# A change to a kernel

A Trainium2 kernel in Tile for eight cores. Each change is traced through the code before it is run; then its result is given, and at the end why.

## The inputs

From the reference program:

~~~python
D_MODEL = 1024
BATCH = 1
SEQ = 256
DEPTH = 2
CHUNK = 64
Q_BLOCK = 128
D_FF = 2816
NORM_EPS = 1e-6
A_HEADS = 4
A_QK_DIM = 64
A_V_DIM = 2 * A_QK_DIM
A_WIDTH = A_HEADS * A_V_DIM
A_COLS = 3 * A_WIDTH
B_HEAD_DIM = 64
B_WIDTH = D_MODEL - A_WIDTH
B_HEADS = B_WIDTH // B_HEAD_DIM
B_DECAY_RANK = 64
B_A_RANK = 64
B_GATE_RANK = 128
B_VRES_RANK = 32
B_LN_EPS = 64e-5
B_COLS = 3 * B_WIDTH + B_DECAY_RANK + B_A_RANK + B_GATE_RANK
B_SPLITS = [B_WIDTH, 2 * B_WIDTH, 3 * B_WIDTH, 3 * B_WIDTH + B_DECAY_RANK,
            3 * B_WIDTH + B_DECAY_RANK + B_A_RANK]
EVEN_IN = A_COLS + B_COLS
C_HEADS = 4
C_QK_DIM = D_MODEL // C_HEADS
C_V_DIM = 2 * C_QK_DIM
C_QK_WIDTH = C_HEADS * C_QK_DIM
C_V_WIDTH = C_HEADS * C_V_DIM
ODD_IN = 2 * C_QK_WIDTH + 2 * C_V_WIDTH
N_EVEN = (DEPTH + 1) // 2
N_ODD = DEPTH // 2
kernel_name = 'hybrid_diffattn_rwkv7_retention_macaron'
~~~

The reference program's inputs, by name, type and shape, before any split over the cores:

~~~text
x: bfloat16 [1, 256, 1024]
norms: bfloat16 [2, 6, 1024]
ffn_wgu: bfloat16 [2, 2, 1024, 5632]
ffn_wd: bfloat16 [2, 2, 2816, 1024]
even_w_in: bfloat16 [1, 1024, 3328]
even_w_out: bfloat16 [1, 1024, 1024]
diff_lam: bfloat16 [1, 4, 64]
diff_subln: bfloat16 [1, 128]
rwkv_mu: bfloat16 [1, 1792]
rwkv_vec: bfloat16 [1, 7, 512]
rwkv_w_up: bfloat16 [1, 64, 512]
rwkv_a_up: bfloat16 [1, 64, 512]
rwkv_g_up: bfloat16 [1, 128, 512]
rwkv_v0: bfloat16 [0, 512]
rwkv_v_down: bfloat16 [0, 512, 32]
rwkv_v_up: bfloat16 [0, 32, 512]
odd_w_in: bfloat16 [1, 1024, 6144]
odd_w_out: bfloat16 [1, 2048, 1024]
~~~

## The kernel

This version passes the check below. Parts that the changes do not touch are left out, as marked.

~~~python
import math
import numpy as np
import ml_dtypes
import concourse.bass as bass
import concourse.tile as tile
from concourse import mybir
BF = mybir.dt.bfloat16
F32 = mybir.dt.float32
I32 = mybir.dt.int32
A = mybir.AluOpType
AF = mybir.ActivationFunctionType
NR = 8
SEQ = 256
D = 1024
T = 128
KT = 8
# ... lines 17 to 29 left out
def _shared_consts():
    p = np.arange(128)
    ident = np.eye(128, dtype=np.float32)
    ones = np.full((128, 128), 1.0 / 1024, np.float32)
    blk64 = (p[:, None] // 64 == p[None, :] // 64).astype(np.float32)
    cent = ident - blk64 / 64
    strict_u = (p[:, None] < p[None, :]).astype(np.float32)
    incl_u = (p[:, None] <= p[None, :]).astype(np.float32)
    strict_l = strict_u.T
    blk16 = (p[:, None] // 16 == p[None, :] // 16).astype(np.float32)
    parts = [ident, ones, cent, strict_u, incl_u, ones * 2, strict_u * blk16, strict_l * blk16]
# ... lines 41 to 47 stand in the diff
    for c in range(NR):
# ... lines 49 to 63 stand in the diff
    def add(self, gen, ready):
        self.streams.append([gen, ready, None])
    def run(self):
        while self.streams:
            best = None
# ... lines 69 to 78 left out
            try:
                r = next(s[0])
# ... lines 81 to 83 left out
            if r[0] == "stop":
                self.events.setdefault("stopped", []).append(s)
                self.streams.remove(s)
            elif r[0] == "wait":
                s[2] = r[1]
            elif r[0] == "set":
                self.events[r[1]] = s[1] + r[2]
            elif r[0] == "spawn":
                self.add(r[1], s[1])
# ... lines 93 to 97 left out
class K:
    def __init__(self, tc, ins, outs):
        self.tc, self.nc, self.ins, self.outs = tc, tc.nc, ins, outs
    def wt(self, H, shape, dt, tag, bufs=1):
        return self.work.tile(shape, dt, tag=f"{tag}{H}", name=f"{tag}{H}", bufs=bufs)
    def pmm(self, H, dt=F32):
        return self.ps.tile([128, 512 if dt is F32 else 1024], dt, tag=f"mm{H}", name=f"mm{H}", bufs=2)
    def pst(self, H, dt=F32):
        return self.ps.tile([128, 512 if dt is F32 else 1024], dt, tag=f"st{H}", name=f"st{H}", bufs=1)
    def pat(self, H, dt=F32):
        return self.ps.tile([128, 512 if dt is F32 else 1024], dt, tag="at", name="at", bufs=1)
    def rsq(self, H, src, parts, n, eps, tag):
        nc = self.nc
        ln = self.wt(H, [128, n], F32, tag + "l")[0:parts, :]
        out = self.wt(H, [128, n], F32, tag + "o")[0:parts, :]
        if eps is None:
            nc.scalar.activation(ln, src, AF.Ln)
        else:
            nc.scalar.activation(ln, src, AF.Ln, bias=eps[0:parts, :])
        nc.scalar.activation(out, ln, AF.Exp, scale=-0.5)
        return out
    def sig_of(self, out, e):
        self.nc.scalar.activation(e, e, AF.Ln, bias=self.one1[0:e.shape[0], :])
        self.nc.scalar.activation(out, e, AF.Exp, scale=-1.0)
    def wdma(self, out, in_):
        i = self.nc.sync.dma_start(out=out, in_=in_)
        if self.paced is not None:
            if len(self.paced) >= 3:
                self.tc.add_manual_dep(
                    i.ins, self.paced[-3].ins.name,
                    mybir.DependencyInfo(mybir.DependencyClass.Sync, mybir.DependencyReason.DATA),
                    reason="pace weight loads")
            self.paced.append(i)
# ... lines 131 to 137 stand in the diff
        xo = C.tile([32, D], BF, name="xo")
        nc.sync.dma_start(out=xa[0][:], in_=ins["x"][0, 0:128, :])
        nc.scalar.dma_start(out=sc[:, 0:512], in_=shared[:, 0:512])
        nc.scalar.dma_start(out=nrow[:], in_=ins["norms"].rearrange("l i (k p) -> (l i k) p", p=128))
        nc.scalar.dma_start(out=xa[1][:], in_=ins["x"][0, 128:256, :])
        pid = nc.sync.partition_id()
        h = pid // 2
        m = pid % 2
        self.wgu, self.wd = {}, {}
        self.paced = None
        def ffn_gu(l, i, split):
            wg = W.tile([128, KT, 2 * FF], BF, tag="wgu", name=f"wgu{l}{i}", bufs=2)
            src = ins["ffn_wgu"]
            for k0 in range(0, KT, split):
                s = src[l, i, k0 * 128:(k0 + split) * 128, :].rearrange("(k p) (g c) -> p k g c", p=128, g=2)
                for g in range(2):
                    self.wdma(out=wg[:, k0:k0 + split, g * FF:(g + 1) * FF],
                                      in_=s[:, :, g, bass.ds(pid * FF, FF)])
            self.wgu[l, i] = wg
        def ffn_d(l, i):
            wd = W.tile([128, 3, D], BF, tag="wd", name=f"wd{l}{i}", bufs=2)
            s = ins["ffn_wd"]
            for j in range(2):
                self.wdma(out=wd[:, j, :], in_=s[l, i, j * 128:(j + 1) * 128, :])
            self.wdma(out=wd[0:96, 2, :], in_=s[l, i, 256:352, :])
            self.wd[l, i] = wd
        ffn_gu(0, 0, 2)
        for H in range(2):
            self.wdma(out=xo[16 * H:16 * H + 16, :], in_=ins["x"][0, bass.ds(pid * 16 + 128 * H, 16), :])
        ffn_d(0, 0)
        prow = C.tile([32, 128], BF, name="prow")
# ... lines 169 to 171 left out
        two = lambda ap, n: ap.unsqueeze(1).to_broadcast([n, 2, 64])
        for i in range(3):
            self.wdma(out=prow[i:i + 1, :].rearrange("o (a c) -> o a c", a=2),
                      in_=two(mu[0:1, bass.ds(512 * i + pid * 64, 64)], 1))
        self.wdma(out=prow[3:5, :], in_=mu[0:1, 1536:1792].rearrange("o (a c) -> (o a) c", a=2))
        self.wdma(out=prow[5:12, :].rearrange("o (a c) -> o a c", a=2), in_=two(ins["rwkv_vec"][0, :, :], 7))
        self.wdma(out=prow[12:13, 0:64], in_=ins["diff_subln"][0:1, bass.ds(m * 64, 64)])
        wup = C.tile([64, 64], BF, name="wup")
        aup = C.tile([128, 64], BF, name="aup")
        gup = C.tile([128, 64], BF, name="gup")
        self.wdma(out=wup[:], in_=ins["rwkv_w_up"][0])
# ... lines 183 to 192 stand in the diff
        self.paced = []
        self.wdma(out=sc[:, 512:1408], in_=shared[:, 512:1408])
        self.xin, self.xo, self.sc = xa, xo, sc
        self.ident = sc[:, 0:128]
        self.ones = sc[:, 128:256]
        self.cent = sc[:, 256:384]
        self.su_iu = sc[:, 384:640]
        self.su_sl16 = sc[:, 768:1024]
        self.off16 = sc[:, 1024:1152]
# ... lines 202 to 206 left out
        cols = [(576, None, 256), (448, 2048 + pid * 64, 64), (384, 1536 + pid * 64, 64), (512, 2560 + pid * 64, 64),
                (0, h * 128, 128), (128, 512 + h * 128, 128), (256, 1024 + pid * 64, 64),
                (320, 1024 + h * 128 + (1 - m) * 64, 64)]
        for dst, off, n in cols:
            s = src[0, :, 3072:3328] if off is None else src[0, :, bass.ds(off, n)]
            self.wdma(out=we[:, :, dst:dst + n], in_=s.rearrange("(k p) c -> p k c", p=128))
        self.we = we
        woe = W.tile([128, D], BF, name="woe")
        self.wdma(out=woe[0:64, :], in_=ins["even_w_out"][0, bass.ds(pid * 64, 64), :])
        self.wdma(out=woe[64:128, :], in_=ins["even_w_out"][0, bass.ds(512 + pid * 64, 64), :])
        self.woe = woe
        ffn_gu(0, 1, 2)
        ffn_d(0, 1)
        ffn_gu(1, 0, 2)
        ffn_d(1, 0)
# ... lines 222 to 227 stand in the diff
            self.wdma(out=wo[:, :, dst:dst + 256],
                              in_=src[0, :, bass.ds(off, 256)].rearrange("(k p) c -> p k c", p=128))
        self.wo = wo
        ffn_gu(1, 1, 2)
        ffn_d(1, 1)
    def prep_small(self):
        nc, C, W = self.nc, self.cp, self.work
        pt = self.pst(0, BF)
        nc.tensor.transpose(pt[:, 0:96], self.nrow[:], self.ident[0:96, 0:96])
        g = C.tile([128, 2, 6, KT], F32, name="g")
# ... lines 238 to 241 left out
    def prep_x(self):
        nc, C = self.nc, self.cp
        ptx = self.pst(1, BF)
        for k in range(KT):
            nc.tensor.transpose(ptx[:, k * 32:(k + 1) * 32], self.xo[:, k * 128:(k + 1) * 128], self.ident[0:32, 0:32])
        self.x, self.x2 = [], []
        for H in range(2):
            x = C.tile([128, KT, 16], F32, name=f"x{H}")
            nc.vector.tensor_copy(x[:], ptx[:, 0:256].rearrange("p (k t) -> p k t", k=KT)[:, :, H * 16:H * 16 + 16])
            self.x.append(x)
            x2 = C.tile([128, KT, 16], BF, name=f"x2{H}")
            nc.scalar.activation(x2[:], x[:], AF.Square)
            self.x2.append(x2)
    def prep_even(self):
        nc, C, W = self.nc, self.cp, self.work
        pt = self.pat(1, BF)
        nc.tensor.transpose(pt[:, 0:32], self.prow[:], self.ident[0:32, 0:32])
        pv = C.tile([128, 32], F32, name="pv")
        nc.vector.tensor_copy(pv[:], pt[:, 0:32])
        one_m = C.tile([128, 5], F32, name="one_m")
        nc.vector.tensor_scalar(one_m[:], pv[:, 0:5], -1.0, 1.0, A.mult, A.add)
        self.mu, self.one_m = pv, one_m
        v = lambda i: pv[:, 5 + i:6 + i]
        hw = C.tile([128, 4], F32, name="hw")
        nc.vector.tensor_scalar(hw[:, 0:2], pv[:, 5:7], -1.0, None, A.mult)
        nc.vector.tensor_scalar(hw[:, 2:3], v(3), -1.0, 1.0, A.mult, A.add)
        self.w0n, self.a0n, self.kaq = (hw[:, i:i + 1] for i in range(3))
        self.kk_g, self.ka, self.rk_g, self.lnw, self.lnb = v(2), v(3), v(4), v(5), v(6)
        sl = C.tile([64, 1], F32, name="sl")
        nc.vector.tensor_scalar(sl[:], pv[0:64, 12:13], 0.8, None, A.mult)
        self.subln = sl[:]
        lp = C.tile([1, 2, 64], F32, name="lp")
# ... lines 274 to 276 left out
        ls = C.tile([1, 2], F32, name="ls")
        nc.vector.reduce_sum(ls[:], lp[:], axis=mybir.AxisListType.X)
        nc.scalar.activation(ls[:], ls[:], AF.Exp)
        lam = C.tile([1, 1], F32, name="lam")
        nc.vector.scalar_tensor_tensor(lam[:], ls[:, 1:2], -1.0, ls[:, 0:1], A.mult, A.add)
        nc.vector.tensor_scalar(lam[:], lam[:], -1.0, -0.2, A.mult, A.add)
        onef = C.tile([1, 128], F32, name="onef")
# ... lines 284 to 286 left out
        nlam = C.tile([128, 1], F32, name="nlam")
        nc.vector.tensor_copy(nlam[:], pl[:, 0:1])
        self.nlam = nlam[:]
        self.zerof = C.tile([128, 128], F32, name="zerof")
        nc.vector.memset(self.zerof[:], 0.0)
    def first_h(self, H):
        nc = self.nc
        x = self.xin[H]
        sq = self.work.tile([128, D], BF, tag="junk", name="fsq")
        ss = self.wt(H, [128, 1], F32, "fss")
        nc.scalar.activation(sq[:], x[:], AF.Square, scale=1.0 / 32, accum_out=ss[:])
        rs = self.rsq(H, ss[:], 128, 1, self.eps6, "fr")
# ... lines 299 to 317 left out
    def out_proj(self, H, lhs_list, rhs_list, extra=None):
# ... lines 319 to 321 left out
        for hb in range(2):
            ps = self.pmm(H)
# ... lines 324 to 339 left out
    def exchange_rs(self, key, part, n=128):
# ... lines 341 to 344 left out
        inc = cc.remote_dma_broadcast_einops(lv, part[:], remote_sem=sem, rearrange="R p S f -> S p R f")
        cc.wait_inc(sem, inc, acquire=[land[:]])
        return lv
    def exchange_ag(self, key, src, n):
# ... lines 349 to 352 left out
        inc = cc.remote_dma_broadcast_einops(lv, src, remote_sem=sem, repeat="R p f -> S p R f")
        cc.wait_inc(sem, inc, acquire=[land[:]])
        return lv
    def reduce_norm(self, H, lv, gi, gnext, key, scale=None):
# ... lines 357 to 364 left out
        S = self.wt(H, [128, KT, 48], BF, "S48")
# ... lines 366 to 376 left out
        ps = self.pat(H)
        for k in range(KT):
            nc.tensor.matmul(ps[:, 0:n], lhsT=self.ones, rhs=S[:, k, 0:n], start=(k == 0), stop=(k == KT - 1))
        if gnext is not None:
            for k in range(KT):
                nc.tensor.matmul(ps[:, 48:64], lhsT=self.ones, rhs=self.x2[H][:, k, :], start=(k == 0), stop=(k == KT - 1))
        rs = self.rsq(H, ps[:, 0:16], 128, 16, self.eps6, "r1")
        rb = rs.unsqueeze(1).to_broadcast([128, KT, 16])
        if gnext is None:
            nc.vector.tensor_tensor(fg[:], fg[:], rb, A.mult)
            nc.vector.tensor_tensor(x[:], x[:], fg[:], A.add)
            yield (200, 700)
            return None
        v = self.wt(H, [128, 16], F32, "vss")
        nc.vector.tensor_tensor(v[:], rs, ps[:, 32:48], A.mult)
        nc.vector.tensor_tensor(v[:], v[:], ps[:, 16:32], A.add)
        nc.vector.tensor_tensor(v[:], v[:], rs, A.mult)
        nc.vector.tensor_tensor(v[:], v[:], ps[:, 48:64], A.add)
        rs2 = self.rsq(H, v[:], 128, 16, self.eps6, "r2")
        nc.vector.tensor_tensor(fg[:], fg[:], rb, A.mult)
        nc.vector.tensor_tensor(x[:], x[:], fg[:], A.add)
        xg = self.wt(H, [128, KT, 16], F32, "xg")
        gb2 = self.g[:, gnext[0], gnext[1], :].unsqueeze(2).to_broadcast([128, KT, 16])
        nc.vector.tensor_tensor(xg[:], x[:], gb2, A.mult)
        hs = self.wt(H, [128, 16, KT], BF, "hs")
        nc.vector.tensor_tensor(hs[:].rearrange("p t k -> p k t"), xg[:], rs2.unsqueeze(1).to_broadcast([128, KT, 16]), A.mult)
        nc.scalar.activation(self.x2[H][:], x[:], AF.Square)
        lv = self.exchange_ag(("a",) + key + (H,), hs[:].rearrange("p t k -> p (t k)"), 128)
# ... lines 405 to 407 left out
    def ffn(self, l, i, h, H):
        nc = self.nc
        wg, wd = self.wgu[l, i], self.wd[l, i]
        act = self.wt(H, [128, 3, T], BF, "act")
        s = self.wt(H, [128, 3, T], F32, "fs")
        bank = [self.pmm(H), self.pmm(H), self.pst(H)]
        reg = lambda n: bank[n // 2][:, (n % 2) * 128:(n % 2) * 128 + 128]
        def silu(sz, j0, j1, g):
            o = s[0:sz, j0:j1, :]
            nc.scalar.activation(o, g, AF.Exp, scale=-1.0)
            self.sig_of(o, o)
            nc.vector.tensor_tensor(o, o, g, A.mult)
        for n in range(6):
# ... lines 421 to 425 left out
            elif n == 3:
# ... lines 427 to 430 left out
            nc.vector.tensor_tensor(act[0:sz, j, :], s[0:sz, j, :], reg(3 + j)[0:sz, :], A.mult)
        part = yield from self.out_proj(H, [wd[0:sz, j, :] for j, sz in enumerate(FSZ)],
                                        [act[0:sz, j, :] for j, sz in enumerate(FSZ)])
        lv = self.exchange_rs(("r", l, 2 * i, H), part)
        yield (770, 2300)
# ... lines 436 to 508 stand in the diff
        c0, n = self.ZT[t]
        if n == 128:
            self.mmk(z[:, 1 + 128 * H:129 + 128 * H], self.we, c0, n, h)
        else:
            self.mmk(z[64 * H:64 * H + 64, 1:129], self.we, c0, n, h)
    def even_first(self, h):
        self.z = {"wa": self.pmm(0), "k": self.pmm(0)}
        rv = self.pmm(1)
        self.z["r"], self.z["v"] = rv[:, 0:129], rv[:, 256:385]
        self.z["g"] = self.pmm(1)
        for t in ("wa", "k", "r", "v", "g"):
            self.nc.vector.memset(self.z[t][0:self.ZT[t][1], 0:1], 0.0)
        for t in ("wa", "k", "r", "v", "g"):
            self.zproj(0, t, h)
# ... lines 523 to 614 stand in the diff
            nc.tensor.matmul(ps1[H][:, 0:256], lhsT=bk[hs, 0:128], rhs=ar[hs, :], start=True, stop=True)
            nc.tensor.matmul(ps1[H][:, 256:384], lhsT=ar[hs, 0:128], rhs=bk[hs, 0:128], start=True, stop=True)
        quad = lambda t: t.rearrange("p (h a t) -> p h a t", h=2, a=2)
# ... lines 618 to 626 stand in the diff
        vc = jt("vc", BF)
        X = jt("X", BF, 192)
# ... lines 629 to 635 stand in the diff
            pq = [self.pst(0), self.pst(1)]
# ... lines 637 to 672 stand in the diff
                nc.scalar.copy(P[:, H * 256:H * 256 + n], pp[H][:, 0:n])
        pp = [self.pst(0), self.pst(1)]
        for H in range(2):
            nc.tensor.matmul(pp[H][:, 0:128], lhsT=hh(To, H), rhs=hh(NM, H), start=True, stop=True)
            nc.tensor.matmul(pp[H][:, 128:256], lhsT=hh(NM, H), rhs=hh(To, H), start=True, stop=True)
        P = jt("UT", BF, 512, 2)
        evac(P, pp, 256)
        py1 = self.pmm(0)
        for H in range(2):
            nc.tensor.matmul(py1[:, cols[H]], lhsT=hh(NM, H), rhs=X[:, cols[H]], start=True, stop=True)
# ... lines 683 to 685 left out
        for lev in range(3):
            if lev < 2:
                p2 = [self.pst(0), self.pst(1)]
                for H in range(2):
                    P0, P1 = P[:, H * 256:H * 256 + 128], P[:, H * 256 + 128:H * 256 + 256]
                    nc.tensor.matmul(p2[H][:, 0:128], lhsT=P1, rhs=P0, start=True, stop=True)
                    if lev == 0:
                        nc.tensor.matmul(p2[H][:, 128:256], lhsT=P0, rhs=P1, start=True, stop=True)
            pyl = self.pmm(0)
            for H in range(2):
                nc.tensor.matmul(pyl[:, cols[H]], lhsT=P[:, H * 256:H * 256 + 128], rhs=y[:, cols[H]], start=True, stop=True)
            if lev < 2:
                P = jt("UT", BF, 512, 2)
                evac(P, p2, 256 if lev == 0 else 128)
            y2 = jt("ys", BF, 192, 2)
            if lev == 0:
                nc.vector.tensor_tensor(y2[:], y[:], pyl[:, 0:192], A.subtract)
            elif lev == 1:
                nc.vector.tensor_tensor(y2[:], y[:], pyl[:, 0:192], A.add)
# ... lines 705 to 711 stand in the diff
        nc.tensor.matmul(pst[64:128, 0:64], lhsT=bkt[:, 0:64], rhs=y[:, 0:64], start=False, stop=True)
        pQ = self.pst(0)
        nc.tensor.matmul(pQ[64:128, 0:128], lhsT=y[:, 128:192], rhs=hh(UR, 1), start=True, stop=True)
        S0 = jt("S0", BF, 64)
        nc.vector.tensor_scalar(S0[64:128, :], pst[64:128, 0:64], el[64:128, 0:1], None, A.mult)
        Q = jt("Q", BF)
        nc.vector.tensor_tensor(Q[64:128, :], pQ[64:128, 0:128], ar[64:128, 128:256], A.add)
        py = self.pmm(0)
        for H, hs in halves:
            nc.tensor.matmul(py[hs, 0:128], lhsT=vc[:, H * 64:H * 64 + 64], rhs=AR[:, H * 256 + 128:H * 256 + 256],
                             start=True, stop=False)
            nc.tensor.matmul(py[hs, 0:128], lhsT=y[:, H * 64:H * 64 + 64], rhs=hh(UR, H), start=False, stop=(H == 0))
# ... lines 724 to 726 left out
        nc.scalar.activation(sqy[:], py[:, 0:128], AF.Square)
# ... lines 728 to 732 left out
        rs = self.rsq("J", pv[:, 0:128], 128, T, self.eps5, "rv")
        nc.vector.tensor_tensor(yg[:], yg[:], rs, A.mult)
        for H, hs in halves:
            nc.vector.tensor_tensor(self.mixT[H][64:128, :], yg[hs, :], bonus[hs, :], A.add)
        yield (64, 1500)
# ... lines 738 to 744 stand in the diff
        nc.vector.tensor_mul(bonus[:], pb[:, 0:128], v[:])
        nc.gpsimd.tensor_scalar(bonus[:], bonus[:], self.lnb, None, A.add)
        yield
        ptb = self.pmm(1, BF)
        nc.tensor.transpose(ptb[:, 0:64], bk[0:64, 0:128], self.ident[0:64, 0:64])
        nc.tensor.transpose(ptb[:, 64:128], bk[0:64, 128:256], self.ident[0:64, 0:64])
        bkt = jt("bkt", BF)
        nc.scalar.copy(bkt[:], ptb[:, 0:128])
        el = jt("el", F32, 2)
        nc.scalar.activation(el[:, 0:1], bm[:, 1:2], AF.Exp)
        nc.gpsimd.tensor_copy(el[64:128, 1:2], ep[0:64, T:T + 1])
        nc.gpsimd.tensor_mul(el[64:128, 0:1], el[64:128, 0:1], el[64:128, 1:2])
        yield
        pg = self.ps.tile([128, 512], F32, tag="dm", name="pg", bufs=1)
        for H in range(2):
            nc.tensor.matmul(pg[64 * H:64 * H + 64, 0:128], lhsT=self.gup[:], rhs=sg[:, H * 128:H * 128 + 128],
                             start=True, stop=True)
        g = jt("gate")
        nc.scalar.copy(g[:], pg[:, 0:128])
# ... lines 764 to 766 left out
    def odd(self, H, h):
        nc, W, E = self.nc, self.work, self.ep
        wo = self.wo
        qk = E.tile([128, 4, T], BF, name=f"oqk{H}")
        ps = self.pmm(H)
        for c in range(4):
            self.mmk(ps[:, c * 128:(c + 1) * 128], wo, c * 128, 128, h)
            yield (520, 0)
        nc.scalar.copy(qk[:].rearrange("p c t -> p (c t)"), ps[:])
        psv = self.pmm(H)
        for k in range(KT):
            nc.tensor.matmul(psv[:, 0:256], lhsT=h(k), rhs=wo[:, k, 512:768], start=(k == 0), stop=(k == KT - 1))
        v = E.tile([128, 256], BF, name=f"ov{H}")
        nc.vector.tensor_copy(v[:], psv[:, 0:256])
        self.okT[H], self.ov[H] = qk, v
# ... lines 782 to 784 left out
        psg = self.pmm(H)
# ... lines 786 to 788 left out
        sg = self.wt(H, [128, 256], F32, "e0")
        nc.scalar.activation(sg[:], psg[:, 0:256], AF.Exp, scale=-1.0)
        self.sig_of(sg[:], sg[:])
        nc.vector.tensor_tensor(sg[:], sg[:], psg[:, 0:256], A.mult)
        nk = H + 1
        if H == 1:
            yield ("wait", "oqk0")
        pss = self.pmm(H)
        sd = self.wt(H, [128, 2, T], BF, "sd")
        for kb in range(nk):
            for d in range(2):
                nc.tensor.matmul(pss[:, kb * 128:(kb + 1) * 128], lhsT=self.okT[kb][:, 2 + d, :], rhs=qk[:, d, :],
                                 start=(d == 0), stop=(d == 1))
        for kb in range(nk):
# ... lines 803 to 805 left out
        py = self.pmm(H)
# ... lines 807 to 810 left out
        sq = self.wt(H, [128, 2, T], BF, "pT")
# ... lines 812 to 824 left out
    def odd_scale(self, H):
        def go(lv):
            nc = self.nc
            pp = self.pmm(H)
            for hh in range(4):
                for m in range(2):
                    nc.tensor.matmul(pp[:, hh * 128:(hh + 1) * 128], lhsT=self.ident, rhs=lv[:, 2 * hh + m, 0:128],
                                     start=(m == 0), stop=(m == 1))
            sv = lv[:, :, 128:144].rearrange("p (h m) t -> p h m t", m=2)
            sp = self.wt(H, [128, 4, 16], F32, "osp")
            nc.vector.tensor_tensor(sp[:], sv[:, :, 0, :], sv[:, :, 1, :], A.add)
            rs = self.rsq(H, sp[:].rearrange("p h t -> p (h t)"), 128, 64, self.eps6, "or")
            rsv = rs.rearrange("p (h t) -> p h t", h=4)
            o = self.wt(H, [128, 4, KT, 16], BF, "oscl")
            for h2 in range(2):
                nc.vector.tensor_tensor(
                    o[:, 2 * h2:2 * h2 + 2], pp[:, h2 * 256:(h2 + 1) * 256].rearrange("p (h k t) -> p h k t", h=2, k=KT),
# ... lines 842 to 844 left out
            for hh in range(4):
                nc.tensor.matmul(f[:, 0:128], lhsT=self.ident, rhs=o[:, hh, :, :].rearrange("p k t -> p (k t)"),
                                 start=(hh == 0), stop=(hh == 3))
            return f
        return go
    def finish(self, H):
        nc, W = self.nc, self.work
        x = self.x[H]
        xb = self.wt(H, [128, 16, KT], BF, "xb")
# ... lines 854 to 856 left out
        nc.tensor.transpose(pt[:, 0:128], xb[:].rearrange("p t k -> p (t k)"), self.ident[:])
        o = self.wt(H, [128, 128], BF, "ho")
# ... lines 859 to 862 left out
    def run(self):
        from contextlib import ExitStack
        tc, nc = self.tc, self.nc
        with ExitStack() as st:
# ... lines 867 to 869 left out
            self.ep = pool("e", 1)
# ... lines 871 to 873 left out
            self.ps = st.enter_context(tc.psum_pool(name="ps", bufs=1))
            self.lands = {}
            for l in range(2):
                for s in range(3):
                    for H in range(2):
                        n = NR * (144 if (l == 1 and s == 1) else 128)
                        self.lands["r", l, s, H] = self.lp.tile([128, n], BF, name=f"lr{l}{s}{H}")
                    for H in range(2):
# ... lines 882 to 887 stand in the diff
                self.sems = list(cc.sems)
                cst = self.cp.tile([128, 3], F32, name="cst")
                for i, val in enumerate((1.0, 1e-6, 64e-5)):
                    nc.vector.memset(cst[:, i:i + 1], val)
                self.one1, self.eps6, self.eps5 = (cst[:, i:i + 1] for i in range(3))
# ... lines 893 to 895 left out
                self.mixT = [self.ep.tile([128, T], BF, name=f"mix{H}") for H in range(2)]
                cond = Conductor(self.keep_warm)
                self.dummy = self.ps.tile([128, 512], F32, tag="dm", name="dm", bufs=1)
                cond.add(self.main(0), 4500)
# ... lines 900 to 906 stand in the diff
                self.dummy = self.ps.tile([128, 512], F32, tag="dm", name="dm2", bufs=1)
                with tc.manual_schedule(engines=MANUAL):
                    cond.run()
    def even_mixer(self):
# ... lines 911 to 920 stand in the diff
        for H in range(2):
            gen = self.out_proj(H, [self.woe], [self.mixT[H][:]])
            while True:
                try:
                    next(gen)
                except StopIteration as e:
                    part = e.value
# ... lines 928 to 934 stand in the diff
        for l in range(2):
            lv = yield from self.ffn(l, 0, h, H)
            if l == 0 and H == 0:
                self.prep_x()
                self.prep_even()
            h = yield from self.reduce_norm(H, lv, (l, 1), (l, 2), (l, 0))
            if l == 0:
                self.hh[H] = h
# ... lines 943 to 954 left out
~~~

## The check

Each version is built for the chip and then run in the instruction-level simulator with its race detector on. The run must end, and the outputs must be finite and agree with the reference within bounds. A version can fail by a data race, a semaphore race, a deadlock, NaN or inf, wrong values, a read of memory that it has not written, or a refusal by the build. The simulator fills memory that was never written with NaN and refuses most reads of bytes that still belong to an earlier tile. Tile gives a tile its slot at its first write; tiles of one tag take their slots in the order in which the code first writes them, while other ready work may be reordered; a deadlock over slots is found when the kernel is built.

## Change 1, to the kernel above

~~~diff
--- before.py
+++ after.py
@@ -41,7 +41,8 @@
     parts += [strict_l * (1 - blk16), blk64, blk64 / 64]
     return np.concatenate(parts, axis=1).astype(ml_dtypes.bfloat16)
 def _core_consts():
-    out = np.zeros((NR, 128, 640), np.float32)
+    out = np.zeros((NR, 128, 256), np.float32)
+    sb = np.zeros((NR, 128, 384), np.float32)
     i = np.arange(SEQ, dtype=np.float64)
     dist = np.abs(i[:, None] - i[None, :])
     allowed = (i[None, :] // 64) <= (i[:, None] // 64)
@@ -49,15 +50,16 @@
         h = c // 2
         slope = 2.0 ** (-8.0 / 4 * (h + 1))
         bias = np.where(allowed, -slope * dist, -1.0e30)
-        out[c, :, 0:128] = bias[0:128, 0:128]
-        out[c, :, 128:384] = bias[128:256, :]
+        sb[c, :, 0:128] = bias[0:128, 0:128]
+        sb[c, :, 128:384] = bias[128:256, :]
         g = 1.0 - 2.0 ** (-5.0 - h)
         dm = np.where(allowed, np.exp(math.log(g) * dist), 0.0) / 16.0
-        out[c, :, 384:512] = dm[0:128, 0:128].T
-        out[c, :, 512:640] = dm[128:256, 0:128].T
-    return out
+        out[c, :, 0:128] = dm[0:128, 0:128].T
+        out[c, :, 128:256] = dm[128:256, 0:128].T
+    return out, sb.astype(ml_dtypes.bfloat16)
 FILL = 0.5
 MANUAL = {mybir.EngineType.PE}
+MANUAL3 = {mybir.EngineType.PE, mybir.EngineType.Activation, mybir.EngineType.DVE}
 class Conductor:
     def __init__(self, filler):
         self.streams, self.events, self.pe, self.filler = [], {}, 0.0, filler
@@ -131,7 +133,9 @@
     def load_all(self):
         nc, ins, W, C = self.nc, self.ins, self.wp, self.cp
         shared = nc.inline_tensor(_shared_consts(), name="shared_consts")
-        percore = nc.inline_tensor(_core_consts(), name="core_consts")
+        masks, sbias = _core_consts()
+        percore = nc.inline_tensor(masks, name="core_consts")
+        sbias = nc.inline_tensor(sbias, name="score_bias")
         xa = [self.work.tile([128, D], BF, tag="big", name=f"xin{H}", bufs=4) for H in range(2)]
         sc = C.tile([128, 1408], BF, name="sc")
         nrow = C.tile([96, 128], BF, name="nrow")
@@ -183,10 +187,11 @@
         self.wdma(out=aup[64:128, :], in_=ins["rwkv_a_up"][0])
         self.wdma(out=gup[:], in_=ins["rwkv_g_up"][0])
         self.wup, self.aup, self.gup = wup, aup, gup
-        pc = C.tile([128, 640], F32, name="pc")
-        self.wdma(out=pc[:], in_=percore[bass.ds(pid, 1), :, :].rearrange("o p c -> p (o c)"))
-        self.biasA, self.biasB = pc[:, 0:128], pc[:, 128:384]
-        self.dmask = [pc[:, 384:512], pc[:, 512:640]]
+        pb = C.tile([128, 384], BF, name="pb")
+        self.wdma(out=pb[:], in_=sbias[bass.ds(pid, 1), :, :].rearrange("o p c -> p (o c)"))
+        self.sbias = [pb[:, 0:128], pb[:, 128:384]]
+        pc = C.tile([128, 256], F32, name="pc")
+        self.dmask = [pc[:, 0:128], pc[:, 128:256]]
         lamr = C.tile([1, 256], BF, name="lamr")
         self.wdma(out=lamr[:], in_=ins["diff_lam"][0].rearrange("(o a) b -> o (a b)", o=1))
         self.nrow, self.prow, self.lamr = nrow, prow, lamr
@@ -222,6 +227,7 @@
         woo = W.tile([128, 2, D], BF, name="woo")
         self.wdma(out=woo[:], in_=ins["odd_w_out"][0].rearrange("(j p) c -> p j c", p=128))
         self.woo = woo
+        self.wdma(out=pc[:], in_=percore[bass.ds(pid, 1), :, :].rearrange("o p c -> p (o c)"))
         wo = W.tile([128, KT, 1024], BF, tag="win", name="wo")
         src = ins["odd_w_in"]
         for dst, off in ((0, h * 256), (256, 1024 + h * 256), (512, 2048 + pid * 256), (768, 4096 + pid * 256)):
@@ -436,73 +442,84 @@
         return lv
     def a_proj(self, H, h):
         nc, E, we = self.nc, self.ep, self.we
-        qk = E.tile([128, 2, T], BF, name=f"qk{H}")
-        v = E.tile([128, 128], BF, name=f"va{H}")
+        q = self.qA[H]
+        kv = E.tile([128, 2, T], BF, name=f"kv{H}")
         ps = self.pst(0) if H == 0 else self.ps.tile([128, 512], F32, tag="dm", name="ap", bufs=1)
         self.mmk(ps[:, 0:128], we, 0, 128, h)
-        yield (520, 0)
+        yield
         self.mmk(ps[:, 128:256], we, 128, 128, h)
-        yield (520, 0)
+        yield
         for k in range(KT):
             nc.tensor.matmul(ps[:, 256:384], lhsT=h(k), rhs=we[:, k, 256:384], start=(k == 0), stop=(k == KT - 1))
-        nc.scalar.copy(qk[:].rearrange("p a t -> p (a t)"), ps[:, 0:256])
-        nc.scalar.copy(v[:], ps[:, 256:384])
-        self.qA[H], self.kT[H], self.vA[H] = qk, qk[:, 1, :], v
-        yield (520, 500)
+        yield
+        for mp in range(2):
+            ms = slice(64 * mp, 64 * mp + 64)
+            nc.scalar.mul(q[ms, mp, :], ps[ms, 0:128], 0.125)
+        nc.vector.tensor_copy(kv[:].rearrange("p a t -> p (a t)"), ps[:, 128:384])
+        self.kT[H], self.vA[H] = kv[:, 0, :], kv[:, 1, :]
+        yield
     def a_core(self, H):
         nc = self.nc
-        qk = self.qA[H]
+        q = self.qA[H]
         nk = H + 1
-        bias = self.biasA if H == 0 else self.biasB
-        es, cs = [], []
-        pscs = self.pat(H)
+        n = nk * 128
+        pscs = self.pat(H) if H == 0 else self.pmm(1)
         for mp in range(2):
-            psc = pscs[:, mp * 256:mp * 256 + 256]
+            o = mp * 256
+            nc.tensor.matmul(pscs[:, o:o + n], lhsT=self.ident, rhs=self.sbias[H], start=True, stop=False)
             for kb in range(nk):
-                nc.tensor.matmul(psc[:, kb * 128:(kb + 1) * 128], lhsT=qk[64 * mp:64 * mp + 64, 0, :],
-                                 rhs=self.kT[kb][64 * mp:64 * mp + 64, :], start=True, stop=True)
-            s = self.wt(H, [128, 256], F32, "s")[:, 0:nk * 128]
-            nc.vector.scalar_tensor_tensor(s, psc[:, 0:nk * 128], 0.125, bias, A.mult, A.add)
-            mx = self.wt(H, [128, 1], F32, "mx")
-            nc.vector.reduce_max(mx[:], s, axis=mybir.AxisListType.X)
-            nmx = self.wt(H, [128, 1], F32, "nmx")
-            nc.vector.tensor_scalar(nmx[:], mx[:], -1.0, None, A.mult)
-            e = self.wt(H, [128, 256], F32, f"e{mp}")[:, 0:nk * 128]
-            sm = self.wt(H, [128, 1], F32, f"sm{mp}")
-            nc.scalar.activation(e, s, AF.Exp, bias=nmx[:], accum_out=sm[:])
-            rc = self.wt(H, [128, 1], F32, f"rc{mp}")
-            nc.vector.reciprocal(rc[:], sm[:])
+                nc.tensor.matmul(pscs[:, o + kb * 128:o + (kb + 1) * 128], lhsT=q[:, mp, :],
+                                 rhs=self.kT[kb], start=False, stop=(kb == nk - 1))
+        yield
+        mx = self.wt(H, [128, 2], F32, "mx")
+        nc.vector.reduce_max(mx[:], pscs[:].rearrange("p (m k) -> p m k", m=2)[:, :, 0:n], axis=mybir.AxisListType.X)
+        nmx = self.wt(H, [128, 2], F32, "nmx")
+        nc.vector.tensor_scalar(nmx[:], mx[:], -1.0, None, A.mult)
+        yield
+        es = []
+        sm = self.wt(H, [128, 2], F32, "sm")
+        for mp in range(2):
+            e = self.wt(H, [128, 256], F32, f"e{mp}")[:, 0:n]
+            nc.scalar.activation(e, pscs[:, mp * 256:mp * 256 + n], AF.Exp, bias=nmx[:, mp:mp + 1], accum_out=sm[:, mp:mp + 1])
             es.append(e)
-            cs.append(rc)
-        yield (64 * 2 * nk, 3000)
-        nc.vector.tensor_scalar(cs[1][:], cs[1][:], self.nlam, None, A.mult)
-        t = self.wt(H, [128, 256], F32, "s")[:, 0:nk * 128]
-        nc.scalar.mul(t, es[1], cs[1][:])
-        p = self.wt(H, [128, 256], BF, "pp")[:, 0:nk * 128]
-        nc.vector.scalar_tensor_tensor(p, es[0], cs[0][:], t, A.mult, A.add)
+        yield
+        rc = self.wt(H, [128, 2], F32, "rc")
+        nc.vector.reciprocal(rc[:], sm[:])
+        nc.vector.tensor_scalar(rc[:, 1:2], rc[:, 1:2], self.nlam, None, A.mult)
+        yield
+        t = self.wt(H, [128, 256], F32, "s")[:, 0:n]
+        nc.scalar.mul(t, es[1], rc[:, 1:2])
+        yield
+        p = self.wt(H, [128, 256], BF, "pp")[:, 0:n]
+        nc.vector.scalar_tensor_tensor(p, es[0], rc[:, 0:1], t, A.mult, A.add)
+        yield
         ptp = self.pat(H, BF)
         for kb in range(nk):
             nc.tensor.transpose(ptp[:, kb * 128:(kb + 1) * 128], p[:, kb * 128:(kb + 1) * 128], self.ident[:])
-        pT = self.wt(H, [128, 256], BF, "pT")[:, 0:nk * 128]
-        nc.scalar.copy(pT, ptp[:, 0:nk * 128])
-        yield (64 * nk, 600)
+        yield
+        pT = self.wt(H, [128, 256], BF, "pT")[:, 0:n]
+        nc.scalar.copy(pT, ptp[:, 0:n])
+        yield
         po = self.pat(H)
         for kb in range(nk):
-            nc.tensor.matmul(po[:, 0:128], lhsT=pT[:, kb * 128:(kb + 1) * 128], rhs=self.vA[kb][:],
+            nc.tensor.matmul(po[:, 0:128], lhsT=pT[:, kb * 128:(kb + 1) * 128], rhs=self.vA[kb],
                              start=(kb == 0), stop=(kb == nk - 1))
+        yield
         sq = self.wt(H, [128, 128], BF, "asq")
         ss = self.wt(H, [128, 1], F32, "ass")
         nc.scalar.activation(sq[:], po[:, 0:128], AF.Square, scale=128 ** -0.5, accum_out=ss[:])
+        rs = self.rsq(H, ss[:], 128, 1, self.eps6, "ar")
         oa = self.wt(H, [128, 64], BF, "oa")
         nc.scalar.copy(oa[:], po[:, 0:64])
-        rs = self.rsq(H, ss[:], 128, 1, self.eps6, "ar")
+        yield
         dg = self.wt(H, [128, 128], BF, "dg")
         nc.vector.tensor_scalar(dg[:], self.ident[:], rs, None, A.mult)
-        yield (64 * nk, 2000)
+        yield
         pr = self.pat(H)
         nc.tensor.matmul(pr[0:64, 0:128], lhsT=oa[:], rhs=dg[:], start=True, stop=True)
+        yield
         nc.vector.tensor_scalar(self.mixT[H][0:64, :], pr[0:64, 0:128], self.subln, None, A.mult)
-        yield (64, 300)
+        yield
     ZT = {"wa": (576, 128), "k": (448, 64), "r": (384, 64), "v": (512, 64), "g": (704, 128)}
     def zproj(self, H, t, h):
         z = self.z[t]
@@ -523,92 +540,91 @@
             if t in "krv":
                 self.nc.vector.tensor_copy(self.z[t][64:128, 0:1], self.z[t][0:64, T:T + 1])
             yield (530, 0)
-    def shifted(self, t, i, n, out):
+    def shifted(self, t, i, n, out, on_act):
         nc, z = self.nc, self.z[t]
         za = self.wt("J", [128, n], F32, f"za{n}", 2)
-        nc.scalar.mul(za[:], z[:, 1:n + 1], self.one_m[:, i:i + 1])
+        if on_act:
+            nc.scalar.mul(za[:], z[:, 1:n + 1], self.one_m[:, i:i + 1])
+        else:
+            nc.vector.tensor_scalar(za[:], z[:, 1:n + 1], self.one_m[:, i:i + 1], None, A.mult)
         nc.vector.scalar_tensor_tensor(out[:], z[:, 0:n], self.mu[:, i:i + 1], za[:], A.mult, A.add)
         return out
     def even_b(self):
         nc, E = self.nc, self.ep
+        act = nc.scalar.activation
+        vec = nc.vector
         ct = EXPH
         h = self.hh[1]
         jt = lambda tag, dt=F32, n=T, bufs=1: self.wt("J", [128, n], dt, tag, bufs)
         halves = ((0, slice(0, 64)), (1, slice(64, 128)))
+        one = self.one1
         self.zproj(1, "wa", h)
-        xs = self.shifted("wa", 3, 256, jt("xs", BF, 256))
+        xs = self.shifted("wa", 3, 256, jt("xs", BF, 256), True)
+        self.zproj(1, "k", h)
+        k = self.shifted("k", 1, T, jt("k"), True)
         tw = jt("tw", BF, 256)
-        tf = jt("tf", F32, 256)
-        nc.scalar.activation(tf[0:64, :], xs[0:64, :], AF.Exp, scale=2.0)
-        self.sig_of(tf[0:64, :], tf[0:64, :])
-        nc.vector.tensor_scalar(tw[0:64, :], tf[0:64, :], -2.0, 1.0, A.mult, A.add)
-        yield (520, 0)
-        self.zproj(1, "k", h)
-        k = self.shifted("k", 1, T, jt("k"))
+        tf = jt("tf", F32, 256)[0:64, :]
+        act(tf, xs[0:64, :], AF.Exp, scale=2.0)
+        act(tf, tf, AF.Ln, bias=one[0:64, :])
+        act(tf, tf, AF.Exp, scale=-1.0)
         sq = jt("ksq", BF)
-        nc.scalar.activation(sq[:], k[:], AF.Square, scale=self.kk_g)
-        yield (520, 0)
+        act(sq[:], k[:], AF.Square, scale=self.kk_g)
         self.zproj(1, "r", h)
-        yield (520, 0)
         self.zproj(1, "v", h)
-        r = self.shifted("r", 0, T, jt("r"))
-        v = self.shifted("v", 2, T, jt("v"))
-        yield (520, 0)
-        pu = self.pmm(0)
-        for H, hs in halves:
-            nc.tensor.matmul(pu[hs, 0:128], lhsT=self.wup[:], rhs=tw[0:64, H * 128:H * 128 + 128], start=True, stop=True)
+        r = self.shifted("r", 0, T, jt("r"), False)
+        vec.tensor_scalar(tw[0:64, :], tf, -2.0, 1.0, A.mult, A.add)
+        v = self.shifted("v", 2, T, jt("v"), False)
+        vb = jt("vb", BF)
+        nc.gpsimd.tensor_copy(vb[:], v[:])
+        yield "z"
         pa = self.pst(1)
         for H, hs in halves:
             nc.tensor.matmul(pa[hs, 0:128], lhsT=self.aup[64:128, :], rhs=xs[64:128, H * 128:H * 128 + 128],
                              start=True, stop=True)
+        pu = self.pmm(0)
+        for H, hs in halves:
+            nc.tensor.matmul(pu[hs, 0:128], lhsT=self.wup[:], rhs=tw[0:64, H * 128:H * 128 + 128], start=True, stop=True)
         nc.tensor.matmul(pa[:, 128:256], lhsT=self.blk64, rhs=sq[:], start=True, stop=True)
-        th = jt("th")
-        nc.scalar.activation(th[:], pu[:, 0:128], AF.Exp, scale=-1.0, bias=self.w0n)
-        self.sig_of(th[:], th[:])
+        yield "up"
+        th, av, rm = jt("th"), jt("av"), jt("rm")
+        act(th[:], pu[:, 0:128], AF.Exp, scale=-1.0, bias=self.w0n)
+        vec.tensor_scalar(rm[:], pa[:, 128:256], 1e-24, None, A.max)
+        act(av[:], pa[:, 0:128], AF.Exp, scale=-1.0, bias=self.a0n)
+        act(th[:], th[:], AF.Ln, bias=one)
+        act(av[:], av[:], AF.Ln, bias=one)
+        yield "el0"
+        self.zproj(1, "g", h)
+        yield "g"
+        act(th[:], th[:], AF.Exp, scale=-1.0)
+        rnl = jt("rnl")
+        act(rnl[:], rm[:], AF.Ln)
         S = jt("S", F32, 1 + T)
         nc.gpsimd.memset(S[:, 0:1], 0.0)
-        nc.vector.tensor_tensor_scan(S[:, 1:T + 1], th[:], self.zerof[:], 0.0, A.add, A.add)
+        vec.tensor_tensor_scan(S[:, 1:T + 1], th[:], self.zerof[:], 0.0, A.add, A.add)
+        act(av[:], av[:], AF.Exp, scale=-1.0)
+        act(rnl[:], rnl[:], AF.Exp, scale=-0.5)
         bm = jt("bm", F32, 2)
-        nc.vector.tensor_scalar(bm[:, 0:1], S[:, 64:65], ct, None, A.mult)
-        nc.vector.tensor_scalar(bm[:, 1:2], S[:, 64:65], -ct, None, A.mult)
-        rm = jt("rm")
-        nc.vector.tensor_scalar(rm[:], pa[:, 128:256], 1e-24, None, A.max)
-        rn = self.rsq("J", rm[:], 128, T, None, "rn")
-        av = jt("av")
-        nc.scalar.activation(av[:], pa[:, 0:128], AF.Exp, scale=-1.0, bias=self.a0n)
-        self.sig_of(av[:], av[:])
-        ep = jt("ep", F32, 1 + T)
-        nc.scalar.activation(ep[:], S[:], AF.Exp, bias=bm[:, 0:1], scale=-ct)
-        en = jt("en")
-        nc.scalar.activation(en[:], S[:, 1:T + 1], AF.Exp, bias=bm[:, 1:2], scale=ct)
-        kk = jt("kk")
-        nc.vector.scalar_tensor_tensor(kk[:], k[:], self.kk_g, rn, A.mult, A.mult)
-        b = jt("b")
-        nc.vector.tensor_mul(b[:], kk[:], av[:])
-        ar = jt("ar", BF, 256)
-        bk = jt("bk", BF, 256)
-        nc.vector.tensor_mul(ar[:, 0:128], kk[:], ep[:, 0:T])
-        nc.vector.tensor_mul(bk[:, 0:128], b[:], en[:])
-        nc.vector.tensor_mul(ar[:, 128:256], r[:], ep[:, 1:T + 1])
-        kf = jt("kf")
+        vec.tensor_scalar(bm[:, 0:1], S[:, 64:65], ct, None, A.mult)
+        vec.tensor_scalar(bm[:, 1:2], S[:, 64:65], -ct, None, A.mult)
+        kk, b = jt("kk"), jt("b")
+        vec.scalar_tensor_tensor(kk[:], k[:], self.kk_g, rnl[:], A.mult, A.mult)
+        ep, en = jt("ep", F32, 1 + T), jt("en")
+        act(ep[:], S[:], AF.Exp, bias=bm[:, 0:1], scale=-ct)
+        act(en[:], S[:, 1:T + 1], AF.Exp, bias=bm[:, 1:2], scale=ct)
+        vec.tensor_mul(b[:], kk[:], av[:])
+        ar, bk = jt("ar", BF, 256), jt("bk", BF, 256)
+        vec.tensor_mul(ar[:, 0:128], kk[:], ep[:, 0:T])
+        vec.tensor_mul(ar[:, 128:256], r[:], ep[:, 1:T + 1])
+        vec.tensor_mul(bk[:, 0:128], b[:], en[:])
+        rr, kf, kp = jt("rr"), jt("kf"), jt("kp")
+        nc.gpsimd.tensor_scalar(rr[:], r[:], self.rk_g, None, A.mult)
         nc.gpsimd.tensor_scalar(kf[:], av[:], self.ka, self.kaq, A.mult, A.add)
-        kp = jt("kp")
         nc.gpsimd.tensor_mul(kp[:], k[:], kf[:])
-        nc.vector.tensor_mul(bk[:, 128:256], kp[:], en[:])
+        vec.tensor_mul(bk[:, 128:256], kp[:], en[:])
         rk = jt("rk", BF)
-        rr = jt("rr")
-        nc.gpsimd.tensor_scalar(rr[:], r[:], self.rk_g, None, A.mult)
         nc.gpsimd.tensor_mul(rk[:], rr[:], kp[:])
-        vb = jt("vb", BF)
-        nc.gpsimd.tensor_copy(vb[:], v[:])
-        yield (300, 0)
-        self.zproj(1, "g", h)
-        xg = self.shifted("g", 4, 256, jt("xg", F32, 256))
-        sg = jt("sg", BF, 256)
-        nc.scalar.activation(xg[:], xg[:], AF.Exp, scale=-1.0)
-        self.sig_of(sg[:], xg[:])
-        yield (520, 3000)
-        self.jb = bk, ep, bm, rk, v, sg
+        yield "el1"
+        self.jb = bk, ep, bm, rk, v
         ps1, ps2 = [self.pmm(0), self.pmm(1)], [None, None]
         UT = jt("UT", BF, 512, 2)
         for H, hs in halves:
@@ -618,9 +634,6 @@
         m16 = self.su_sl16.rearrange("p (a t) -> p a t", a=2)
         for H in range(2):
             nc.vector.tensor_tensor(quad(UT[:])[:, H], ps1[H][:].rearrange("p (a t) -> p a t", a=4)[:, 0:4:2, :], m16, A.mult)
-        for H, hs in halves:
-            ps2[H] = self.pmm(H)
-            nc.tensor.matmul(ps2[H][:, 0:256], lhsT=bk[hs, 128:256], rhs=ar[hs, :], start=True, stop=True)
         NM = jt("NM", BF, 256, 2)
         To, UR = jt("To", BF, 256), jt("UR", BF, 256)
         AR = jt("AR", BF, 512)
@@ -629,7 +642,8 @@
         hh = lambda t, H, n=128: t[:, H * n:(H + 1) * n]
         ib = self.ident.unsqueeze(1).to_broadcast([128, 2, 128])
         two = lambda t: t.rearrange("p (h t) -> p h t", h=2)
-        yield (300, 700)
+        vec.tensor_tensor(two(NM[:]), ib, quad(UT[:])[:, :, 0, :], A.subtract)
+        yield "ps1"
         for step in range(3):
             U = lambda H: UT[:, H * 256:H * 256 + 128]
             Tt = lambda H: UT[:, H * 256 + 128:H * 256 + 256]
@@ -637,36 +651,39 @@
             for H in range(2):
                 nc.tensor.matmul(pq[H][:, 0:128], lhsT=Tt(H), rhs=U(H), start=True, stop=True)
                 nc.tensor.matmul(pq[H][:, 128:256], lhsT=U(H), rhs=Tt(H), start=True, stop=True)
-            if step == 0:
-                nc.vector.tensor_tensor(two(NM[:]), ib, quad(UT[:])[:, :, 0, :], A.subtract)
-                for H in range(2):
-                    nc.vector.tensor_mul(hh(AR, H, 256), ps2[H][:, 0:256], self.su_iu)
-                for H in range(2):
-                    nc.vector.tensor_mul(hh(To, H), ps1[H][:, 256:384], self.off16)
-                for H in range(2):
-                    nc.vector.tensor_mul(hh(UR, H), ps1[H][:, 128:256], self.su_iu[:, 128:256])
             UT = jt("UT", BF, 512, 2)
             for H in range(2):
                 nc.scalar.copy(hh(UT, H, 256), pq[H][:, 0:256])
-            yield (260, 600)
+            if step == 0:
+                for H, hs in halves:
+                    ps2[H] = self.pmm(H)
+                    nc.tensor.matmul(ps2[H][:, 0:256], lhsT=bk[hs, 128:256], rhs=ar[hs, :], start=True, stop=True)
+                for H in range(2):
+                    vec.tensor_mul(hh(To, H), ps1[H][:, 256:384], self.off16)
+                vec.tensor_mul(hh(AR, 0, 256), ps2[0][:, 0:256], self.su_iu)
+            elif step == 1:
+                pvc = self.pmm(0)
+                nc.tensor.matmul(pvc[:, 0:128], lhsT=vb[:], rhs=self.cent, start=True, stop=True)
+                nc.scalar.copy(vc[:], pvc[:, 0:128])
+            yield "sq"
             pn = self.ps.tile([128, 512], F32, tag="dm", name="pn", bufs=1)
             for H in range(2):
                 nc.tensor.matmul(hh(pn, H), lhsT=UT[:, H * 256 + 128:H * 256 + 256], rhs=hh(NM, H), start=True, stop=True)
             NM2 = jt("NM", BF, 256, 2)
-            nc.vector.tensor_tensor(NM2[:], pn[:, 0:256], NM[:], A.add)
+            vec.tensor_tensor(NM2[:], pn[:, 0:256], NM[:], A.add)
             NM = NM2
             if step == 0:
-                pvc = self.pmm(0)
-                nc.tensor.matmul(pvc[:, 0:128], lhsT=vb[:], rhs=self.cent, start=True, stop=True)
-                nc.scalar.copy(vc[:], pvc[:, 0:128])
+                vec.tensor_mul(hh(AR, 1, 256), ps2[1][:, 0:256], self.su_iu)
+                for H in range(2):
+                    vec.tensor_mul(hh(UR, H), ps1[H][:, 128:256], self.su_iu[:, 128:256])
             elif step == 1:
                 px = self.pmm(1)
                 for H in range(2):
                     nc.tensor.matmul(px[:, H * 64:H * 64 + 64], lhsT=AR[:, H * 256:H * 256 + 128], rhs=vc[:, H * 64:H * 64 + 64],
                                      start=True, stop=True)
                 nc.tensor.matmul(px[:, 128:192], lhsT=ar[64:128, 0:128], rhs=self.ident[64:128, 64:128], start=True, stop=True)
-                nc.vector.tensor_copy(X[:], px[:, 0:192])
-        yield (130, 400)
+                vec.tensor_copy(X[:], px[:, 0:192])
+            yield "nm"
         cols = (slice(0, 64), slice(64, 192))
         def evac(P, pp, n):
             for H in range(2):
@@ -705,7 +722,7 @@
             else:
                 nc.vector.scalar_tensor_tensor(y2[:], pyl[:, 0:192], -1.0, y[:], A.mult, A.subtract)
             y = y2
-            yield (400 if lev < 2 else 130, 400)
+            yield f"lev{lev}"
         bkt, el, g, bonus = self.jx
         pst = self.pmm(1)
         nc.tensor.matmul(pst[64:128, 0:64], lhsT=bkt[:, 64:128], rhs=vc[:, 0:64], start=True, stop=False)
@@ -738,7 +755,13 @@
     def even_extra(self):
         nc = self.nc
         jt = lambda tag, dt=F32, n=T, bufs=1: self.wt("J", [128, n], dt, tag, bufs)
-        bk, ep, bm, rk, v, sg = self.jb
+        bk, ep, bm, rk, v = self.jb
+        xg = self.shifted("g", 4, 256, jt("xg", F32, 256), True)
+        yield "xg"
+        sg = jt("sg", BF, 256)
+        nc.scalar.activation(xg[:], xg[:], AF.Exp, scale=-1.0)
+        self.sig_of(sg[:], xg[:])
+        yield "sg"
         pb = self.pmm(1)
         nc.tensor.matmul(pb[:, 0:128], lhsT=self.blk64, rhs=rk[:], start=True, stop=True)
         bonus = jt("bonus")
@@ -882,6 +905,10 @@
                         self.lands["a", l, s, H] = self.lp.tile([128, NR * 128], BF, name=f"la{l}{s}{H}")
             outs = [t[:] for t in self.lands.values()]
             self.qA, self.hh = {}, {}
+            for H in range(2):
+                q = self.ep.tile([128, 2, T], BF, name=f"q{H}")
+                nc.gpsimd.memset(q[:], 0.0)
+                self.qA[H] = q
             self.kT, self.vA, self.okT, self.ov = {}, {}, {}, {}
             with tc.collective(replica_groups=[list(range(8))], shared_outs=outs, sems=24) as cc:
                 self.cc = cc
@@ -900,7 +927,7 @@
                 cond.add(self.main(1), 7000)
                 with tc.manual_schedule(engines=MANUAL):
                     cond.run()
-                with tc.manual_schedule(engines=MANUAL):
+                with tc.manual_schedule(engines=MANUAL3):
                     self.even_mixer()
                 for n, st in enumerate(sorted(cond.events.pop("stopped"), key=lambda st: st[1])):
                     cond.add(st[0], cond.pe + 2300 + 600 * n)
@@ -911,10 +938,17 @@
         b, x = self.even_b(), self.even_extra()
         a = [self.a_proj(0, self.hh[0]), self.a_proj(1, self.hh[1])]
         c = [self.a_core(0), self.a_core(1)]
-        order = [b, b, b, b, a[0], b, b, a[0], a[0], c[0], a[1], a[1], a[1],
-                 b, b, b, c[1], c[0], b, b, c[0], b, x, c[0], b, x, c[1], b, x, c[1], b, c[1], b, b, b]
+        a0, a1, c0, c1 = a[0], a[1], c[0], c[1]
+        order = [(b, "z"), a0, a0, (b, "up"), a0, (b, "el0"), a0, (b, "g"), a1, a1, c0, a1, (b, "el1"), c0, (b, "ps1"), c0,
+                 (b, "sq"), c0, (x, "xg"), a1, (b, "nm"), c0, (b, "sq"), c0, c1, (b, "nm"), c0, c1, c0, (x, "sg"), (b, "sq"), c0,
+                 (b, "nm"), c1, c0, b, c1, c0, c0, (b, "lev0"), c1, c0, x, c1, (b, "lev1"), x, c1, (b, "lev2"), c1, x, c1,
+                 b, c1, b, c1, c1, b, c1]
         for gen in order:
-            next(gen)
+            if isinstance(gen, tuple):
+                gen, name = gen
+                assert next(gen) == name
+            else:
+                next(gen)
         for gen in a + c + [b, x]:
             assert next(gen, None) is None
         self.even_lv = []
@@ -928,7 +962,7 @@
                     break
             self.even_lv.append(self.exchange_rs(("r", 0, 1, H), part))
     def keep_warm(self, gap):
-        for _ in range(int(gap * FILL / 230)):
+        for _ in range(int((gap - 400) * FILL / 230) if gap > 400 else 0):
             self.nc.tensor.matmul(self.dummy[:], lhsT=self.ident, rhs=self.sc[:, 0:512], start=True, stop=True)
     def main(self, H):
         h = yield from self.first_h(H)
~~~

### Trace

1. Hunks in order.
 - `_core_consts`: now returns `out` (8,128,256) fp32 masks and `sb` (8,128,384) bf16 biases; adds `MANUAL3`.
 - `load_all`: unpacks both; tiles `pb` [128,384] BF and `pc` [128,256] F32; the `pc` load moves after `woo`.
 - `a_proj`: `self.qA[H]` (two padded maps), `kv{H}`; PSUM `st0` for H=0, `dm` for H=1; bare yields.
 - `a_core`: bias enters PSUM by a matmul; `at` for H=0, `mm1` for H=1; [128,2] statistics; 13 yields.
 - `shifted`: ACT or DVE choice. `even_b`: reordered, named yields, the `xg`/`sg` work leaves it; `ps2`, `pvc`, `NM`, `AR`, `To`, `UR` move.
 - `even_extra`: begins with `xg` and `sg`.
 - `run`: `q{H}` zeroed on GpSimd; `MANUAL3` around `even_mixer`.
 - `even_mixer`: new `order`. `keep_warm`: fewer fillers.

2. Constants. The columns are renumbered: `sb` 0:128 and 128:384 feed `self.sbias = [pb[:, 0:128], pb[:, 128:384]]`; `out` 0:128 and 128:256 feed `self.dmask`. Does bf16 lose bias? Slopes are 2^-2, 2^-4, 2^-6, 2^-8 and `dist` is an integer up to 255, eight significant bits, so every product is exact. -1e30 is rounded, but its exponential is still 0. The values hold.

3. Moved `pc` load. The only uses of `pc` printed are the two `dmask` slices, and `odd` is the later layer. The write `self.wdma(out=pc[:], in_=percore[...])` is in the same function, with `percore` still bound, before the odd code is traced. `biasA`/`biasB` had their printed readers in the old `a_core`, which now uses `self.sbias`. Closed.

4. SBUF space. `pc` goes 2560 to 1024 B, `pb` adds 768 B; per half, `q` 512 + `kv` 512 replaces 512 + 256; the `rno` tag goes. The total of these does not grow (-1536 + 768 + 512 - 512). Both `q0` and `q1` live at once in a pool of one buffer; naming by `name=f"mix{H}"` in that pool shows two such live tiles. No shortage.

5. Padded q. `nc.gpsimd.memset(q[:], 0.0)` writes all [128,2,128]; then `nc.scalar.mul(q[ms, mp, :], ps[ms, 0:128], 0.125)` overwrites rows 0:64 of map 0 and 64:128 of map 1. `lhsT=q[:, mp, :]` against all 128 rows of `kT[kb]` adds zeros times finite keys, so each map sums its own 64 rows. 0.125 is a power of two, so bf16 q is scaled exactly. `kv[:, 0, :]` takes `ps` 128:256 (keys) and `kv[:, 1, :]` 256:384 (values), the columns the three projections wrote. GpSimd touches only SBUF here.

6. Accumulation in the score bank. H=1: the bias matmul with `start=True` writes 0:256 of the bank; kb=0 adds to 0:128 and kb=1 to 128:256 with `start=False`, bits set. Then mp=1 `start=True` clears the bits of the whole bank. Does that spoil map 0? The Trainium skill's PSUM page says that only bits are cleared, not data, and map 0 has no matmul left. Map 1 sets 256:512 and adds. For kb=0 `stop` is False, yet the same page says that last_mm has no observable effect on hardware, the kb=1 matmul that follows has `stop` True, and the reader waits on the matmuls. H=0 uses 0:128 and 256:384; `reduce_max` takes `[:, :, 0:n]` with n=128, so the unwritten columns are not read. Its output [128,2] matches the reduced axis, and one PSUM input on VectorE is legal.

7. Softmax. `sm[:, mp:mp+1]` receives each accumulator, `rc` inverts both, column 1 is multiplied by `nlam`, and `t` and `p` use columns 1 and 0. Each row has at least one allowed key, so no sum is zero.

8. Generator counts. `a_proj` has 4 yields; a0 appears 4 times and a1 4 times. `a_core` has 13; c0 and c1 each appear 13 times. x: "xg", "sg", then three plain; the old order also had three plain ones. b: z, up, el0, g, el1, ps1, three pairs sq/nm, one plain, lev0–2, three plain. Lines 683-685, 724-726 and 728-732 are left out; the old order called b 18 times, against 15 printed yields, so three are unseen. New: 12 + 3 levels + last + 3 unseen = 19, and the order has 19. That lev0's assertion is met requires one unseen yield before the levels, which the three lines at 683-685 can hold. `self.jx` is read after lev2; the third plain x precedes that b.

9. `even_b` arithmetic. `tf` and `th`/`av` still pass Exp, Ln with bias 1, Exp with scale -1; `rnl` is Exp(-0.5 Ln rm), the former `rsq`. `S[:, 0:1]` is set by GpSimd before `ep` reads `S[:]`. `tw` is written in "z" and read in "up". `vb` is written in "z" and read at step 1. `AR` half 0 is written in sq 0, half 1 in nm 0, both before `px`; `To` and `UR` before the later solves. `NM` is made at "ps1", before `pn`. Closed by order.

10. Slots, now with PE, ACT and DVE in code order. `st0`: `a_proj(0)` is evacuated before "g", then `pq[0]`. `st1`: `pa` is read by el0, before `pq[1]`. `dm`: `ap` is first written after "g" and read by the fourth a1, which follows "xg" and precedes the first "nm" with `pn`; `pg` comes last. `at`: pscs read at c0(3), ptp written at c0(7) and read at c0(8), po at c0(9) read at c0(10), pr at c0(12) read at c0(13); c1's first `at` is c1(7), later. No reversed pair.

11. `mm0`: wa and k are freed in "z"; pu; ps1[0]; ps2[0]; pvc at sq 1, when ps2[0] has been read in sq 0 and ps1[0] in nm 0. In order.

12. `mm1`, two slots: rv, g, ps1[1], ps2[1], c1's scores, px. rv is freed in "z" and ps1[1] takes that slot. At sq 0, `ps2[H] = self.pmm(H)` with H=1 needs a slot while g is unread and ps1[1] is held until `UR` in nm 0. Does PE wait for ever? The release of g needs the ACT and DVE reads in "xg", which come later in code order than the matmul. On DVE before them stand `To` (reads ps1, complete), `AR` half 0 (reads ps2[0], whose matmul precedes ps2[1]'s) and c0(4)'s reciprocal and multiplication by `nlam` (which need the exps of c0(3)). On ACT stand the two UT copies (need `pq`, earlier on PE). None needs the ps2[1] matmul, and z["g"] was finished at yield "g". ACT and DVE reach `xg`, g is released and PE goes on. `(x, "xg")` also precedes `(b, "nm")`, whose add waits for PE. It is a stall, not a cycle.

13. After that, c1's scores are first written after nm 0, when both ps1[1] and ps2[1] have been read; px takes the other slot and is evacuated in its block; c1(3) frees the scores before `pb`.

14. SBUF rotations: `UT` with two buffers: step 1's tile replaces UT0, read by step 0's `pq` and `NM`; `NM` likewise. `za256` has two buffers for two uses; `za128`'s third use follows the first one's read. No engine waits on its own later instruction. ACT and DVE interlock in el1 (th to scan to bm to ep; rm to rnl to kk) always forward.

15. `keep_warm` yields fewer matmuls into `dummy`, whose result is not read; the 400 only shortens a gap.

16. Weighing. No fault was found. The riskiest new access is the ps2[1] write waiting on g's bank; `(x, "xg")`, placed before the first `(b, "nm")`, with nothing ahead of it depending on that matmul, closes it. Remaining doubt: how the builder treats that slot wait under the three-engine schedule, and the unseen yields. The forecast is a pass.

Verdict before the run: it passes the check (chance of passing: 79 in 100).

### Result

The version passed the check.

## Why change 1 passed

A near version deadlocked:

~~~text
concourse.bass_interp.DeadlockException: Deadlock detected!
Tile wgu11_239 (needed by I-240, InstDMACopy from kernel.py::125) is waiting for a slot of tag 'wgu' of pool 'w' (bufs=2); all of that tag's slots are held by wgu01_205, wgu10_218.
Tile at_990 (needed by I-991, InstMatmult from kernel.py::496) is waiting for a slot of tag 'at' (without tag= or offset=, a tile's tag is its name) of pool 'ps' (bufs=1); all of that tag's slots are held by at_973.
If the tiles on a line above must be live at the same time, raise bufs= for their tag or give some of them another tag.
[cut]
~~~

From that version to this one:

~~~diff
--- before.py
+++ after.py
@@ -443,5 +443,5 @@
     def a_proj(self, H, h):
         nc, E, we = self.nc, self.ep, self.we
-        q = E.tile([128, T], BF, name=f"q{H}")
+        q = self.qA[H]
         kv = E.tile([128, 2, T], BF, name=f"kv{H}")
         ps = self.pst(0) if H == 0 else self.ps.tile([128, 512], F32, tag="dm", name="ap", bufs=1)
@@ -453,7 +453,9 @@
             nc.tensor.matmul(ps[:, 256:384], lhsT=h(k), rhs=we[:, k, 256:384], start=(k == 0), stop=(k == KT - 1))
         yield
-        nc.scalar.mul(q[:], ps[:, 0:128], 0.125)
+        for mp in range(2):
+            ms = slice(64 * mp, 64 * mp + 64)
+            nc.scalar.mul(q[ms, mp, :], ps[ms, 0:128], 0.125)
         nc.vector.tensor_copy(kv[:].rearrange("p a t -> p (a t)"), ps[:, 128:384])
-        self.qA[H], self.kT[H], self.vA[H] = q, kv[:, 0, :], kv[:, 1, :]
+        self.kT[H], self.vA[H] = kv[:, 0, :], kv[:, 1, :]
         yield
     def a_core(self, H):
@@ -462,11 +464,11 @@
         nk = H + 1
         n = nk * 128
-        pscs = self.pat(H)
+        pscs = self.pat(H) if H == 0 else self.pmm(1)
         for mp in range(2):
             o = mp * 256
             nc.tensor.matmul(pscs[:, o:o + n], lhsT=self.ident, rhs=self.sbias[H], start=True, stop=False)
             for kb in range(nk):
-                nc.tensor.matmul(pscs[:, o + kb * 128:o + (kb + 1) * 128], lhsT=q[64 * mp:64 * mp + 64, :],
-                                 rhs=self.kT[kb][64 * mp:64 * mp + 64, :], start=False, stop=(kb == nk - 1))
+                nc.tensor.matmul(pscs[:, o + kb * 128:o + (kb + 1) * 128], lhsT=q[:, mp, :],
+                                 rhs=self.kT[kb], start=False, stop=(kb == nk - 1))
         yield
         mx = self.wt(H, [128, 2], F32, "mx")
@@ -904,4 +906,8 @@
             outs = [t[:] for t in self.lands.values()]
             self.qA, self.hh = {}, {}
+            for H in range(2):
+                q = self.ep.tile([128, 2, T], BF, name=f"q{H}")
+                nc.gpsimd.memset(q[:], 0.0)
+                self.qA[H] = q
             self.kT, self.vA, self.okT, self.ov = {}, {}, {}, {}
             with tc.collective(replica_groups=[list(range(8))], shared_outs=outs, sems=24) as cc:
~~~

The place most likely to break is the single-slot tag `at`. The order traces `c1`'s first step, the score matmuls, after `c0`'s sixth and before `c0`'s seventh, the transposes into `ptp = self.pat(H, BF)`. `pscs = self.pat(H) if H == 0 else self.pmm(1)` puts `c1`'s scores in `mm1`. `at` then serves `c0` until its last step, and `c1` first takes it at its own seventh.

The near version has `pscs = self.pat(H)` for both halves. Its `at_990` cannot get the slot held by `at_973`. Counted from the hunk header, `kernel.py::496` is the `nc.tensor.transpose(ptp...` line; the message names no half, but the numbers do: `c1`'s six score matmuls and the ten tiles and instructions of the second `nm` step fill 974 to 989, so `at_973` is `c1`'s scores and `at_990` is `c0`'s transposes, which wait behind them.

Those scores are released only after `c1`'s third step, the `Exp` activations. Ahead of them on ACT, kept in code order by `MANUAL3`, stands `c0`'s `nc.scalar.copy(pT, ptp[:, 0:n])`, which needs the blocked transposes. The cycle closes. The `wgu11_239` line is likely only a consequence: a weight load waits for FFN work that never starts.

The rule, that a slot is freed only after its tile's last access, fits the message, which names `at_973` as the holder of the slot.

On a chip. No chip run of this version is shown, and a pass in the simulator leaves that open.

The trace in hindsight. The forecast was right. Step 10 decided it: "c1's first `at` is c1(7), later" is the fact whose absence the near version's message shows. The recounts hold: 13 `a_core` yields against 13 calls each, 19 `b` calls, and -768 bytes for the tiles that step 4 names.

Step 16 ranked `ps2[1]` waiting on `g`'s slot as the riskiest access; step 12's argument stands, but the shown failure belongs to `at`. Step 8 rested on left-out lines for three yields of `b`. The pass settles that count, the `lev0` assertion and how the builder treats the slot wait under three engines in code order.

To carry over. When two generators that share a one-slot PSUM tag are interleaved with ACT and PE both held to code order, check for each new tile of the tag that the previous tile's last reader is not queued behind something that needs the new one.
